# A change to a kernel

A Trainium2 kernel in raw Bass. Each change is traced through the code before it is run; then its result is given, and at the end why.

## The inputs

From the reference program:

~~~python
D_MODEL = 1024
BATCH = 1
SEQ = 512
DEPTH = 1
D_MIX = D_MODEL
D_A = D_MIX // 2
D_B = D_MIX - D_A
HEAD_A = 64
G_A = D_A // HEAD_A
HEAD_B = 64
H_B = D_B // HEAD_B
CHUNK = 128
DECAY_RANK = 64
ICLR_RANK = 64
LN_EPS = 1e-5
GN_EPS = 64e-5
ALPHA = (2 * DEPTH) ** 0.25
BETA = (8 * DEPTH) ** -0.25
N_COLS_A = 3 * D_A
N_COLS_B = 4 * D_B + DECAY_RANK + ICLR_RANK
N_COLS = N_COLS_A + N_COLS_B
DEPTH_2 = 2
CTX_LEN = 256
GRID_W = 64
N_MIXERS = 3
E_BRANCH = 2 * D_MODEL
MLA_HEADS = D_MODEL // 64
MLA_NOPE = 128
MLA_ROPE = 64
MLA_V = 128
MLA_WIDTH = MLA_HEADS * MLA_V
MLA_Q_RANK = D_MODEL // 4
MLA_KV_RANK = D_MODEL // 8
MLA_SPLITS = (MLA_Q_RANK, MLA_Q_RANK + MLA_KV_RANK, MLA_Q_RANK + MLA_KV_RANK + MLA_ROPE)
MLA_IN = MLA_Q_RANK + MLA_KV_RANK + MLA_ROPE + MLA_WIDTH
ROPE_BASE = 10000.0
Q_BLOCK = 128
S5_GROUP = 16
S5_GROUPS = E_BRANCH // S5_GROUP
S5_STATE = 64
S5_CHUNK = 128
DT_MIN = 0.001
DT_MAX = 0.1
CONV_WIDTH = 31
CONV_PAD = CONV_WIDTH // 2
def setup_inputs(seed=0):
    out = dict(first_inputs(seed))
    for name, value in second_inputs(seed + 1).items():
        if name != "x":
            out[name + "_2"] = value
    return out
def setup_inputs(seed=0):
    import zlib
    import numpy as np
    out = dict(_drawn_inputs(seed))
    spreads = {}
    factors = {'b_ada': 3.985,
     'ln_v_g': 8.0,
     'ln_v_b': 8.0,
     'b_spatial': 3.405,
     'w_up': 3.04,
     'k_k': 5.125,
     'k_a': 3.3,
     'gn_g': 7.695,
     'gn_b': 8.0,
     'ln_b': 2.761,
     'c_2': 2.767,
     'ctx_2': 8.0,
     'c_ctx_2': 8.0,
     'b_mod_2': 8.0,
     'mla_w_in_2': 2.946,
     'mla_q_norm_2': 8.0,
     'mla_kv_norm_2': 8.0,
     'mla_w_uq_2': 8.0,
     'mla_w_uk_2': 8.0,
     'mla_w_uv_2': 3.115,
     'mla_w_out_2': 3.155,
     's5_w_in_2': 4.412,
     's5_lam_re_2': 64.0,
     's5_lam_im_2': 64.0,
     's5_log_dt_2': 64.0,
     's5_b_re_2': 64.0,
     's5_b_im_2': 64.0,
     's5_c_re_2': 64.0,
     's5_c_im_2': 64.0,
     's5_d_2': 4.871,
     's5_w_glu_2': 4.421,
     's5_b_glu_2': 51.104,
     's5_w_out_2': 4.358}
    for name, (base, spread) in spreads.items():
        noise = np.random.default_rng([zlib.crc32(name.encode()), seed]).standard_normal(out[name].shape)
        drawn = base * np.exp(spread * noise) if base else spread * noise
        out[name] = __import__('jax').numpy.asarray(drawn.astype(out[name].dtype))
    for name, factor in factors.items():
        out[name] = (out[name] * factor).astype(out[name].dtype)
    return out
~~~

## The kernel

This version passes the check below. Parts that the changes do not touch are left out, as marked.

~~~python
import math
from contextlib import ExitStack
import numpy as np
import concourse.bass as bass
from concourse import mybir
ALU = mybir.AluOpType
ACT = mybir.ActivationFunctionType
AX = mybir.AxisListType
F32 = mybir.dt.float32
F32R = mybir.dt.float32r
P = 128
BANK = 512
D = 1024
KD = D // P
T = 512
# ... lines 16 to 22 left out
CHUNK = 64
# ... lines 24 to 36 left out
GROUPS, STATE, GS = 128, 64, 16
PAIRS = GROUPS // 2
STEP = 8
C_LAT, C_CTX = T // STEP, CTX // STEP
C_ALL = C_CTX + C_LAT
# ... lines 42 to 44 left out
SLOT = KD * P
RING = 6
MASKS = ["ident", "ones", "block_ones", "dup"]
CHUNK_MASKS = ["diag2_lower", "diag2_upper", "incl_upper", "strict_upper",
               "level1", "level2", "level3", "level4", "level5"]
TABLES = {"reset": T, "rope": T, "pick": 8, "rope_halves": T}
# ... lines 51 to 61 left out
def constants():
# ... lines 63 to 76 left out
    masks["strict_upper"] = t < u
    for level in range(1, LEVELS + 1):
        n = 2 ** level
        masks[f"level{level}"] = near(2 * n) & (t // n < u // n)
    out = {k: np.asarray(masks[k], np.float32) for k in MASKS + CHUNK_MASKS}
    out["reset"] = np.tile((np.arange(T) % CHUNK != 0).astype(np.float32), (P, 1))
    pos = np.arange(T, dtype=np.float32)
    inv = (np.float32(10000.0) ** (-np.arange(16, dtype=np.float32) / np.float32(16))).astype(np.float32)
    ang_r = np.floor(pos / 64)[:, None] * inv
    ang_c = (pos % 64)[:, None] * inv
    ang = np.concatenate([ang_r, ang_r, ang_c, ang_c], axis=-1).astype(np.float32)
    sign = np.repeat(np.array([-1, 1, -1, 1], np.float32), 16)
    out["rope"] = np.concatenate([np.cos(ang).T, (np.sin(ang) * sign).T]).astype(np.float32)
    even_odd = lambda a: a.T.reshape(ROPE, 2, 2, P).transpose(2, 0, 1, 3).reshape(P, 2 * P)
    out["rope_halves"] = np.concatenate([even_odd(np.cos(ang)), even_odd(np.sin(ang) * sign)], axis=1).astype(np.float32)
    out["pick"] = ((row // 32 == np.arange(8)[None, :] // 2) & (row % 32 == np.arange(8)[None, :] % 2)).astype(np.float32)
    return np.ascontiguousarray(np.concatenate([out[k] for k in MASKS + CHUNK_MASKS + list(TABLES)], axis=1))
N_MASKS = len(MASKS) * P + len(CHUNK_MASKS) * CHUNK
N_CONST = N_MASKS + sum(TABLES.values())
N_LAGS = 2 * 240
CONST_ROOM = max(N_CONST, len(MASKS) * P + N_LAGS + 8 * C_LAT + 2 * N_B)
FOUR = 4
VECTOR_BATCHES = [[("ada", i) for i in (2 * n, 2 * n + 1, KD + 2 * n, KD + 2 * n + 1)] for n in range(4)]
# ... lines 100 to 107 stand in the diff
    mod1 = [("w_mod_1", i, SLOT, ("mod1", i)) for i in range(3 * KD)]
    out = [("w_out", i, SLOT, ("out", i)) for i in range(KD)]
    s += mod1[:5 * FOUR] + out + mod1[5 * FOUR:]
    s += [("mla_in", i, SLOT, ("mla_in", i)) for i in range(4)]
    s += [("mla_in", i, SLOT, ("mla_in", i)) for i in range(4, 20)]
    s += [("mla_head", i, 768, ("head", i)) for i in range(HEADS)]
    s += [("mla_out", i, SLOT, ("mla_out", i)) for i in range(2 * KD)]
    s += [("s5_in", i, SLOT, ("s5_in", i)) for i in range(2 * KE)]
    s += [("s5_glu", j, SLOT, ("glu", j)) for i in range(KE) for j in (2 * i, 2 * i + 1, 2 * KE + 2 * i, 2 * KE + 2 * i + 1)]
    s += [("s5_out", i, SLOT, ("s5_out", i)) for i in range(2 * KD)]
    return s
class Count:
    def __init__(self, semaphore, table):
        self.semaphore, self.table, self.value = semaphore, table, 0
    def mark(self, *step):
        self.table[step] = (self.semaphore, self.value)
    def up(self, *step):
        self.value += 1
        if step:
            self.mark(*step)
        return self.value
def build(nc, io, known):
    stream = weight_stream()
    slot_of = {key: n for n, (_, _, _, key) in enumerate(stream)}
    memory = ExitStack()
    with memory:
        psum = memory.enter_context(nc.psum_tensor("psum", [P, 8, BANK], F32))
        pe_done = memory.enter_context(nc.semaphore("pe_done"))
        act_done = memory.enter_context(nc.semaphore("act_done"))
        dve_done = memory.enter_context(nc.semaphore("dve_done"))
        pool_done = memory.enter_context(nc.semaphore("pool_done"))
        done = {"pe": pe_done, "act": act_done, "dve": dve_done, "pool": pool_done}
        steps = {}
        pe_count, act_count = Count("pe", steps), Count("act", steps)
        dve_count, pool_count = Count("dve", steps), Count("pool", steps)
        def at(*step):
# ... lines 144 to 149 stand in the diff
        up_loaded = memory.enter_context(nc.semaphore("up_loaded"))
        stored = memory.enter_context(nc.semaphore("stored"))
        slot_loaded = [memory.enter_context(nc.semaphore(f"slot_loaded_{i}")) for i in range(RING)]
        lam_loaded = memory.enter_context(nc.semaphore("lam_loaded"))
        two_semaphores = lambda name: [memory.enter_context(nc.semaphore(f"{name}_{i}")) for i in range(2)]
        c_loaded, c_stored = two_semaphores("c_loaded"), two_semaphores("c_stored")
        b_loaded, b_bar_stored = two_semaphores("b_loaded"), two_semaphores("b_bar_stored")
        table_stored, b_bar_loaded = two_semaphores("table_stored"), two_semaphores("b_bar_loaded")
        b_pow_stored = two_semaphores("b_pow_stored")
        c_pow_ready, b_pow_ready = two_semaphores("c_pow_ready"), two_semaphores("b_pow_ready")
        table_ready, b_bar_ready = two_semaphores("table_ready"), two_semaphores("b_bar_ready")
        u_stored, u_loaded, y_stored = two_semaphores("u_stored"), two_semaphores("u_loaded"), two_semaphores("y_stored")
        y_loaded = [memory.enter_context(nc.semaphore(f"y_loaded_{i}")) for i in range(4)]
        lags_moved = [memory.enter_context(nc.semaphore(f"lags_moved_{i}")) for i in range(4)]
        def sb(stack, name, shape):
            return stack.enter_context(nc.sbuf_tensor(name, [P] + shape, F32))
        ring = sb(memory, "ring", [RING, SLOT])
        const = sb(memory, "const", [CONST_ROOM])
        cols = sb(memory, "cols", [N_COLUMNS])
        xT = sb(memory, "xT", [KD, T])
        eps = sb(memory, "eps", [4])
        misc = sb(memory, "misc", [15 * KD])
        ada = misc[:, 0:3 * KD]
        mods = [misc[:, (3 + 6 * i) * KD:(9 + 6 * i) * KD].rearrange("p (i v) -> p i v", v=2) for i in range(2)]
        def mask(name):
            if name in CHUNK_MASKS:
                n = len(MASKS) * P + CHUNK_MASKS.index(name) * CHUNK
                return const[:, n:n + CHUNK]
            n = MASKS.index(name)
            return const[:, n * P:(n + 1) * P]
        reset = const[:, N_MASKS:N_MASKS + T]
        rope = const[:, N_MASKS + T:N_MASKS + 2 * T]
        pick = const[:, N_MASKS + 2 * T:N_MASKS + 2 * T + 8]
        rope_cos, rope_sin = (const[:, N_MASKS + 2 * T + 8 + i * CTX:N_MASKS + 2 * T + 8 + (i + 1) * CTX] for i in range(2))
        def col(name, i=None):
# ... lines 185 to 190 stand in the diff
        def need_slot(e, key):
            n = slot_of[key]
            e.wait_ge(slot_loaded[n % RING], 16 * (n // RING + 1))
        def bank(n, a=0, b=BANK):
            return psum[:, n, a:b]
        def flat(a, b):
            return psum[:, :, :].rearrange("p b n -> p (b n)")[:, a:b]
        def over(ap, n):
            return ap.unsqueeze(1).broadcast_to([P, n, ap.shape[-1]])
        def along(ap, n):
            return ap.unsqueeze(2).broadcast_to([P, ap.shape[-1], n])
        first = ExitStack()
        rkvg = sb(first, "rkvg", [16, T])
        vectors = sb(first, "vectors", [2, KD, 32])
# ... lines 205 to 211 stand in the diff
                for j, key in enumerate(batch):
                    ins = nc.tensor.matmul(out[32 * j:32 * j + 32, :], vectors[:, min(n // FIRST_MOD, 1), k, :], tile_w(key, k),
                                           start=(k == 0), stop=(k == KD - 1))
            if ks[-1] == KD - 1:
# ... lines 216 to 222 stand in the diff
            pe_count.up("vec", n, "turned")
        def add_rows_dve(dve, n, src):
            layer, part = divmod(n - FIRST_MOD, 6)
            a = FOUR * part
            dst, bias = mods[layer][:, a:a + FOUR, :], along(col(f"b_mod_{layer}")[:, a:a + FOUR], 2)
            dve.wait_ge(*at("vec", n, "turned"))
            src = src.rearrange("p (i v) -> p i v", v=2)
            if part in (2, 3):
                nc.vector.scalar_tensor_tensor(out=dst, in0=src, scalar=1.0, in1=bias, op0=ALU.add, op1=ALU.add).then_inc(dve_done, 1)
            else:
                nc.vector.tensor_tensor(dst, src, bias, ALU.add).then_inc(dve_done, 1)
            dve.wait_ge(dve_done, dve_count.up("vec", n, "added"))
        class LayerNorm:
            def __init__(self, name, z, tokens, sq, stat, gain, shift, eps_col, mean_bank, var_bank):
                self.name, self.z, self.tokens, self.sq, self.stat = name, z, tokens, sq, stat
                self.gain, self.shift, self.eps_col = gain, shift, eps_col
                self.mean_bank, self.var_bank = mean_bank, var_bank
            def sums(self, b):
                return flat(b * BANK + T - self.tokens, b * BANK + T)
            def ones_product(self, b, src, start, stop):
                parts = [(flat(b * BANK, b * BANK + T), self.tokens - T, T)]
                if self.tokens > T:
                    parts = [(flat(b * BANK - CTX, b * BANK), 0, CTX)] + parts
# ... lines 246 to 304 left out
        def phase_end(engine, count, phase):
            count.mark("end", phase, count.semaphore)
            for who in ("pe", "act", "dve", "pool"):
                if who != count.semaphore and known.get(("end", phase, who), ("", 1))[1] > 0:
                    engine.wait_ge(*at("end", phase, who))
        HALF_SLOT = SLOT // 2
# ... lines 311 to 313 left out
        def split_weights(name, buffers, keys, halves=(0, 1)):
            n_buffers = buffers.shape[1]
            units = [(key, hf) for key in keys for hf in range(2)] if len(halves) == 2 else halves
            def source(u):
                key, hf = units[u]
                return slot(key)[:, hf * HALF_SLOT:(hf + 1) * HALF_SLOT]
# ... lines 320 to 327 left out
            def dve_part(dve, u):
# ... lines 329 to 331 left out
                if units[u][1] == 1:
                    dve_count.mark("free", slot_of[units[u][0]])
            def pool_part(pool, u):
# ... lines 335 to 337 left out
                if units[u][1] == 1:
                    pool_count.mark("free", slot_of[units[u][0]])
            def pe_part(pe, u, out, values, first, last):
                pe.wait_ge(*at(name, "rest", u))
                for k in range(UNIT_K):
                    ks = slice(k * P, (k + 1) * P)
                    for n, (w, x) in enumerate(((0, 0), (0, 1), (1, 0))):
                        ins = nc.tensor.matmul(out, rounded(buffer(u, w)[:, ks]), values(x, k),
                                               start=(first and k == 0 and n == 0),
                                               stop=(last and k == UNIT_K - 1 and n == 2))
                ins.then_inc(pe_done, 1)
                pe_count.up(name, "used", u)
            return act_part, dve_part, pool_part, pe_part
        def split_values(split):
            return lambda unit: lambda part, k: rounded(split[:, part, unit * UNIT_K + k, :])
        def split_act(act, name, split, source, k):
            nc.scalar.activation(rounded(split[:, 0, k, :]), source[:, k, :], ACT.Copy).then_inc(act_done, 1)
            act.wait_ge(act_done, act_count.up(name, "rounded", k))
        def split_dve(dve, name, split, source, k):
            dve.wait_ge(*at(name, "rounded", k))
            nc.vector.tensor_tensor(rounded(split[:, 1, k, :]), source[:, k, :], split[:, 0, k, :],
                                    ALU.subtract).then_inc(dve_done, 1)
            dve.wait_ge(dve_done, dve_count.up(name, "rest", k))
        def start_dve(dve):
            for i, v in enumerate((LN_EPS, GN_EPS, NORM_EPS, 1e-12)):
                nc.vector.memset(eps[:, i:i + 1], v).then_inc(dve_done, 1)
                dve.wait_ge(dve_done, dve_count.up())
            dve.wait_ge(small_loaded, 32)
            dve_count.mark("eps")
        hT = sb(first, "hT", [KD, T])
        def vectors_pool(pool):
            nc.gpsimd.memset(vectors[:, :, :, :], 0.0).then_inc(pool_done, 1)
            pool_count.up("vectors_zero")
        def ada_act(act):
            act.wait_ge(small_loaded, 16)
            act.wait_ge(*at("vectors_zero"))
            for dst, name in ((vectors[:, 0, :, 0], "c"), (vectors[:, 1, :, 0], "c_ctx_2"), (vectors[:, 1, :, 1], "c_2")):
                nc.scalar.activation(dst, col(name), ACT.Silu).then_inc(act_done, 1)
                act_count.up("vectors", name)
        def ada_pe(pe):
            pe.wait_ge(*at("vectors", "c"))
            pe.wait_ge(small_loaded, 32)
            for n in range(4):
                rows_pe(pe, n, bank(n, 0, P))
                turn_rows_pe(pe, n, n, bank(4 + n, 0, 8))
        def ada_dve(dve):
            for n in range(4):
                dve.wait_ge(*at("vec", n, "rows"))
                nc.vector.tensor_copy(vec_row[:, n, :], bank(n, 0, P)).then_inc(dve_done, 1)
                dve_count.up("vec", n, "copied")
                shift, scale = (slice(i * KD + 2 * n, i * KD + 2 * n + 2) for i in range(2))
                dve.wait_ge(*at("vec", n, "turned"))
                nc.vector.tensor_tensor(ada[:, shift], bank(4 + n, 0, 4)[:, 0:4:2], col("b_ada")[:, shift],
                                        ALU.add).then_inc(dve_done, 1)
                dve_count.up()
# ... lines 393 to 399 stand in the diff
                    dve_count.up("hT", k)
        wdad = sb(first, "wdad", [T])
        up = sb(first, "up", [D_B])
        gm = ExitStack()
        uT = sb(gm, "uT", [4, T])
        gT = sb(gm, "gT", [4, T])
        vT = sb(gm, "vT", [TT, D_A])
        vsq = sb(gm, "vsq", [TT, D_A])
        vstat = sb(gm, "vstat", [4, 32])
        lnv = sb(gm, "lnv", [2, D_A])
        b_sp = sb(gm, "b_sp", [4, P])
        w_sp = sb(gm, "w_sp", [8, P])
        prev = sb(gm, "prev", [2, T + 1])
        diff = sb(gm, "diff", [T])
        h_split = sb(gm, "h_split", [2, KD, T])
        in_w = sb(gm, "in_w", [4, 2, HALF_SLOT])
        in_w_act, _, in_w_pool, in_w_pe = split_weights("in_w", in_w, [("in", m) for m in IN_ORDER[4:]])
        mixT = hT
        MIXING_JOBS = (16, 18, 20, 22)
        def h_split_act(act):
            for k in range(KD):
                act.wait_ge(*at("hT", k))
                split_act(act, "h_split", h_split, hT, k)
# ... lines 423 to 425 left out
        def project_pe(pe):
            values = split_values(h_split)
            for job, m in enumerate(IN_ORDER):
                b = 1 + job % 5
                if job in MIXING_JOBS:
                    mixing_pe(pe, MIXING_JOBS.index(job))
# ... lines 432 to 437 left out
                if job < 4:
# ... lines 439 to 446 left out
                    pe_count.mark("free", slot_of[("in", m)])
# ... lines 448 to 452 left out
                pe_count.mark("in", "mm", job)
# ... lines 454 to 458 left out
        def project_dve(dve):
# ... lines 460 to 463 left out
            for p in range(W_IN_TILES - FIRST_RAW):
                shift_dve(dve, p)
                if FIRST_RAW + p in MIXING_JOBS:
                    mixing_dve(dve, MIXING_JOBS.index(FIRST_RAW + p))
# ... lines 468 to 480 left out
        def shift_dve(dve, p):
# ... lines 482 to 486 left out
            dst = rkvg[:, i, :] if i < 16 else wdad[:, :]
# ... lines 488 to 538 left out
        def project_one(act, job, m):
# ... lines 540 to 544 left out
            elif m < 8:
# ... lines 546 to 549 left out
                if m == 7:
                    act_count.mark("v_gelu")
            elif m < 12:
                nc.scalar.activation(gT[:, m - 8, :], bank(b), ACT.Silu).then_inc(act_done, 1)
                act.wait_ge(act_done, act_count.up("in", "evac", job))
                act_count.mark("silu_g", m - 8)
            else:
# ... lines 557 to 563 left out
                act_count.mark("raw", p)
# ... lines 565 to 644 left out
        def loop_batches(i):
            return [FIRST_GATE + 3 * i + j for j in range(3)]
        def rwkv_start_dve(dve):
            nc.vector.tensor_scalar(kscale[:, 0, :], col("k_a"), -1.0, 1.0, ALU.mult, ALU.add).then_inc(dve_done, 1)
            dve.wait_ge(dve_done, dve_count.up("kscale"))
        def rwkv_start_act(act):
            nc.scalar.activation(wdad[0:64, :], wdad[0:64, :], ACT.Tanh).then_inc(act_done, 1)
            act.wait_ge(act_done, act_count.up("tanh_wd"))
        def gate_silu_act(act):
            for q in range(NPAIR):
                nc.scalar.activation(rkvg[:, 12 + q, :], rkvg[:, 12 + q, :], ACT.Silu).then_inc(act_done, 1)
                act.wait_ge(act_done, act_count.up("gn", "gate", q))
        def prep_raw_pe(pe, q):
            if q == 0:
                pe.wait_ge(*at("tanh_wd"))
                pe.wait_ge(up_loaded, 16)
                pe.wait_ge(*at("mixed", 3))
            else:
                pe.wait_ge(*at("rw", q - 1, "bonus"))
                pe.wait_ge(*at("rw", q - 1, "tm", TT - 1))
            cs = slice(q * P, (q + 1) * P)
            nc.tensor.matmul(bank(6), up[0:64, cs], wdad[0:64, :], start=True, stop=True).then_inc(pe_done, 1)
            pe_count.up("rw", q, "w_raw")
# ... lines 668 to 673 stand in the diff
            pe_count.up("rw", q, "k_ss")
        def prep_rk_sum_pe(pe, q):
            pe.wait_ge(*at("rw", q, "rk"))
            pe.wait_ge(*at("rw", q, "rate"))
            nc.tensor.matmul(bank(7), mask("block_ones"), tmp[:, :], start=True, stop=True).then_inc(pe_done, 1)
            pe_count.up("rw", q, "rk_sum")
        def prep_turn_pe(pe, q, tt):
            if tt == 0:
                pe.wait_ge(*at("rw", q, "operands"))
                pe.wait_ge(*at("rw", q, "k_norm"))
            elif tt == 1:
                pe.wait_ge(*at("rw", q, "bonus"))
            else:
                pe.wait_ge(*at("rw", q, "tm", tt - 2))
            ts = slice(tt * P, (tt + 1) * P)
            for n, src in enumerate((a_cm[:, ts], be_cm[:, ts], ke_cm[:, ts], rkvg[:, 8 + q, ts])):
                ins = nc.tensor.transpose(bank(6 + tt % 2, n * P, (n + 1) * P), src, mask("ident"))
            ins.then_inc(pe_done, 1)
            pe_count.up("rw", q, "turned", tt)
        def prep_k_sq_act(act, q):
            if q > 0:
                act.wait_ge(*at("rw", q - 1, "AKT"))
            nc.scalar.activation(tmp[:, :], rkvg[:, 4 + q, :], ACT.Square, scale=col("k_k", q)).then_inc(act_done, 1)
# ... lines 697 to 708 left out
            act_count.up("rw", q, "k_scale")
        def prep_norm_act(act, q):
            act.wait_ge(*at("rw", q, "k_ss"))
            nc.scalar.activation(kk[:, :], bank(6), ACT.Sqrt, bias=eps[:, 3:4]).then_inc(act_done, 1)
            act_count.up("rw", q, "k_norm")
        def prep_exp_act(act, q, part):
            act.wait_ge(*at("rw", q, "G"))
            if part == 0:
                nc.scalar.activation(a_cm[:, :], a_cm[:, :], ACT.Exp, scale=DECAY).then_inc(act_done, 1)
                act_count.up()
                nc.scalar.activation(k_cm[:, :], g_cm[:, :], ACT.Exp, scale=-DECAY).then_inc(act_done, 1)
                act.wait_ge(act_done, act_count.up("rw", q, "exp_nG"))
            else:
                nc.scalar.activation(ke_cm[:, :], ke_cm[:, :], ACT.Exp, scale=DECAY).then_inc(act_done, 1)
                act_count.up()
                nc.scalar.activation(g_cm[:, :], g_cm[:, :], ACT.Exp, scale=DECAY).then_inc(act_done, 1)
                act.wait_ge(act_done, act_count.up("rw", q, "exp_G"))
        def prep_tm_act(act, q, tt):
            act.wait_ge(*at("rw", q, "turned", tt))
            if q >= 2 and tt == 0:
                act.wait_ge(*at("rw", q - 2, "y"))
            nc.scalar.activation(tms[q % 2][:, tt, :, :], bank(6 + tt % 2).rearrange("p (n c) -> p n c", n=4),
# ... lines 731 to 736 stand in the diff
        def prep_decays_dve(dve, q):
            nc.vector.tensor_tensor(a_cm[:, :], g_cm[:, :], a_cm[:, :], ALU.subtract).then_inc(dve_done, 1)
            dve_count.up()
            g3 = g_cm[:, :].rearrange("p (c t) -> p c t", t=CHUNK)
            nc.vector.tensor_tensor(ke_cm[:, :].rearrange("p (c t) -> p c t", t=CHUNK),
                                    g3[:, :, CHUNK - 1:CHUNK].broadcast_to([P, NCHUNK, CHUNK]), g3,
                                    ALU.subtract).then_inc(dve_done, 1)
            dve_count.up("rw", q, "G")
        def prep_recip_dve(dve, q, part):
            hs = slice(part * CTX, (part + 1) * CTX)
            dve.wait_ge(*at("rw", q, "k_norm"))
            nc.vector.reciprocal(tmp[:, hs], kk[:, hs]).then_inc(dve_done, 1)
            dve.wait_ge(dve_done, dve_count.up())
        def prep_keys_dve(dve, q):
            k_ = rkvg[:, 4 + q, :]
            nc.vector.scalar_tensor_tensor(out=kk[:, :], in0=k_, scalar=col("k_k", q), in1=tmp[:, :],
                                           op0=ALU.mult, op1=ALU.mult).then_inc(dve_done, 1)
            dve_count.up()
            dve.wait_ge(*at("rw", q, "k_scale"))
            nc.vector.tensor_tensor(k_new[:, :], k_new[:, :], k_, ALU.mult).then_inc(dve_done, 1)
            dve.wait_ge(dve_done, dve_count.up())
        def prep_rk_dve(dve, q):
            nc.vector.scalar_tensor_tensor(out=tmp[:, :], in0=rkvg[:, q, :], scalar=col("r_k", q), in1=k_new[:, :],
# ... lines 760 to 763 left out
        def prep_operands_dve(dve, q, part):
            v = nc.vector
            r_ = rkvg[:, q, :]
# ... lines 767 to 783 left out
        def prep_bonus_dve(dve, q):
            dve.wait_ge(*at("rw", q, "rk_sum"))
            nc.vector.tensor_tensor(rkvg[:, 4 + q, :], bank(7), rkvg[:, 8 + q, :], ALU.mult).then_inc(dve_done, 1)
# ... lines 787 to 792 left out
        def products_pe(pe, q):
# ... lines 794 to 798 left out
            r_ = rkvg[:, q, :]
# ... lines 800 to 963 left out
        def chunk_maps_dve(dve, q):
            v = nc.vector
            dve.wait_ge(*at("rw", q, "r_read"))
            v.tensor_tensor(by_parity(r_read[:, :]), two_banks(0, 0), by_parity(rkvg[:, q, :]), ALU.add).then_inc(dve_done, 1)
# ... lines 968 to 1014 left out
        def y_act_(act, q):
            act.wait_ge(*at("rw", q, "y"))
            nc.scalar.activation(by_parity(rkvg[:, q, :]), two_banks(4, 0), ACT.Copy).then_inc(act_done, 1)
            act.wait_ge(act_done, act_count.up("rw", q, "y_copied"))
        def gn_sum_pe(pe, q):
            pe.wait_ge(*at("rw", q, "y_copied"))
            nc.tensor.matmul(bank(4), mask("block_ones"), rkvg[:, q, :], start=True, stop=True).then_inc(pe_done, 1)
# ... lines 1022 to 1026 left out
        def gn_centre_dve(dve, q):
            y = rkvg[:, q, :]
# ... lines 1029 to 1031 left out
        def gn_sq_act(act, q):
            act.wait_ge(*at("gn", q, "centred"))
            nc.scalar.activation(gn_sq[:, :], rkvg[:, q, :], ACT.Square).then_inc(act_done, 1)
# ... lines 1035 to 1039 left out
        def gn_scale_dve(dve, q):
            y = rkvg[:, q, :]
# ... lines 1042 to 1046 left out
        def gn_gain_act(act, q):
            y = rkvg[:, q, :]
# ... lines 1049 to 1051 left out
        def gn_out_dve(dve, q):
            y = rkvg[:, q, :]
            dve.wait_ge(*at("gn", q, "gained"))
            nc.vector.tensor_tensor(y, y, rkvg[:, 4 + q, :], ALU.add).then_inc(dve_done, 1)
            dve.wait_ge(dve_done, dve_count.up())
            dve.wait_ge(*at("gn", "gate", q))
            nc.vector.tensor_tensor(mixT[:, 4 + q, :], y, rkvg[:, 12 + q, :], ALU.mult).then_inc(dve_done, 1)
            dve.wait_ge(dve_done, dve_count.up("mixT", 4 + q))
        EARLY, LATE = range(0, KD // 2), range(KD // 2, KD)
        def vec_rows_pe(pe, n, ks, *waits):
            for w in waits:
                pe.wait_ge(*at(*w))
            rows_pe(pe, n, vec_bank(n, 0, P), ks)
        def vec_turn_pe(pe, n):
            turn_rows_pe(pe, n, n % 4, vec_bank(n, P, P + 8))
        TAIL_BATCH, NORM_BATCH = len(VECTOR_BATCHES) - 2, len(VECTOR_BATCHES) - 1
# ... lines 1068 to 1073 left out
        def vec_add_dve(dve, n):
# ... lines 1075 to 1078 left out
            a = 2 * KD + FOUR * (n - FIRST_GATE)
            dve.wait_ge(*at("vec", n, "turned"))
            nc.vector.tensor_tensor(ada[:, a:a + FOUR], src[:, 0:8:2], col("b_ada")[:, a:a + FOUR], ALU.add).then_inc(dve_done, 1)
# ... lines 1082 to 1248 left out
        def out_unit_pe(pe, u):
            m, hf = OUT_UNITS[u]
            mix_w_pe(pe, u, bank(m % 4), split_values(mix_split)(hf), hf == 0, hf == 1)
            if hf == 1:
                pe_count.mark("out", m)
# ... lines 1254 to 1326 left out
        def out_dve(dve):
            split_dve(dve, "mix_split", mix_split, mixT, KD - 1)
            for m in range(KD):
                dve.wait_ge(*at("out", m))
                nc.vector.tensor_scalar(xT[:, m, :], xT[:, m, :], ALPHA_1, None, ALU.mult).then_inc(dve_done, 1)
                dve.wait_ge(dve_done, dve_count.up())
                nc.vector.scalar_tensor_tensor(out=xT[:, m, :], in0=bank(m % 4), scalar=ada[:, 2 * KD + m:2 * KD + m + 1],
                                               in1=xT[:, m, :], op0=ALU.mult, op1=ALU.add).then_inc(dve_done, 1)
                dve.wait_ge(dve_done, dve_count.up("residual", m))
                dve_count.mark("ln1", "z", m)
# ... lines 1337 to 1339 left out
        ln1 = LayerNorm("ln1", xT, T, sq, stat, lambda k: col("ln_g", k), lambda k: col("ln_b", k), eps[:, 0:1], 7, 6)
# ... lines 1341 to 1393 left out
        def h2_dve(dve, k):
            dve.wait_ge(*at("ln1", "out", k))
            nc.vector.tensor_scalar(h2[:, k, CTX:TC], xT[:, k, :], mods[0][:, KD + k, 1:2], mods[0][:, k, 1:2],
                                    ALU.mult, ALU.add).then_inc(dve_done, 1)
            dve_count.up("h2", k)
        def ln1_act(act):
            ln1.std_act(act, lambda: vec_copy_act(act, NORM_BATCH))
            for k in range(KD):
                ln1.out_act(act, k, xT[:, k, :], xT[:, k, :])
# ... lines 1403 to 1421 left out
        def ln1_pe(pe):
# ... lines 1423 to 1428 left out
            pe_count.mark("end", "first_block", pe_count.semaphore)
            mla_in_ctx_pe(pe, 2)
            for k in range(KD):
                pe.wait_ge(*at("h2", k))
                for m in range(CTX_AHEAD):
                    o, a, n = parts_of(2 * (m % 3))[1]
                    ins = nc.tensor.matmul(o, tile_w(("mla_in", m), k), h2[:, k, a:a + n], start=(k == 0), stop=(k == KD - 1))
                    if k == KD - 1:
                        ins.then_inc(pe_done, 1)
                        pe_count.up("mla_in", "mm", m)
                        pe_count.mark("free", slot_of[("mla_in", m)])
        def mla_in_pe(pe):
            for m in range(CTX_AHEAD, 20):
# ... lines 1442 to 1450 left out
                pe_count.mark("free", slot_of[("mla_in", m)])
# ... lines 1452 to 1496 left out
        def s5_setup_dve(dve):
# ... lines 1498 to 1507 left out
            dve_count.mark("s5", "exponent")
# ... lines 1509 to 1577 left out
            dve_count.mark("s5", "parameters")
        def tile_cols(m):
            return slice(m * TPD, (m + 1) * TPD)
        def parameter_load(engine, what, m, dst, loaded):
            src = io["bc"][m][:, 2:4, :, :] if what == "c" else io["bc"][m][:, 0:2, :, :]
            engine.dma_start(dst[m % 2].rearrange("p (r t i) -> p r t i", r=2, i=GS), src).then_inc(loaded[m % 2], 16)
        def c_pow_pool(pool):
            for m in range(2):
                parameter_load(pool, "c", m, c_in, c_loaded)
            for m in range(KE):
                pool.wait_ge(*at("s5", "c_pow", m))
                pool.dma_start(io["c_pow"][m], c_pow_out[m % 2]).then_inc(c_stored[m % 2], 16)
# ... lines 1590 to 1610 left out
        def b_bar_pool(pool, m):
            def tt(o, a, b, op, *key):
                nc.gpsimd.tensor_tensor(o, a, b, op).then_inc(pool_done, 1)
                pool.wait_ge(pool_done, pool_count.up(*key))
# ... lines 1615 to 1624 left out
            pool.dma_start(io["b_bar"][m], b_bar_out[m % 2]).then_inc(b_bar_stored[m % 2], 16)
        def table_pool(pool, m):
# ... lines 1627 to 1648 left out
            pool.dma_start(io["table"][m], table_out[m % 2]).then_inc(table_stored[m % 2], 16)
# ... lines 1650 to 1664 left out
        def b_pow_pool(pool):
            for m in range(2):
                pool.dma_start(b_bar_in[m % 2], io["b_bar"][m]).then_inc(b_bar_loaded[m % 2], 16)
            for m in range(KE):
# ... lines 1669 to 1672 left out
                pool.dma_start(io["b_pow"][m], b_pow_out[m % 2]).then_inc(b_pow_stored[m % 2], 16)
                if m + 2 < KE:
                    pool.dma_start(b_bar_in[m % 2], io["b_bar"][m + 2]).then_inc(b_bar_loaded[m % 2], 16)
# ... lines 1676 to 1681 left out
        def b_pow_dve(dve, m, halves=(0, 1)):
            def tt(o, a, b, op, *key):
                nc.vector.tensor_tensor(o, a, b, op).then_inc(dve_done, 1)
                dve.wait_ge(dve_done, dve_count.up(*key))
# ... lines 1686 to 1704 left out
        def mla_in_act(act):
            for m in range(20):
# ... lines 1707 to 1713 left out
                elif m == 2:
                    nc.scalar.activation(ckv[:, :], src, ACT.Copy).then_inc(act_done, 1)
                    act.wait_ge(act_done, act_count.up("mla_in", "evac", m))
                elif m == 3:
# ... lines 1718 to 1788 left out
        def head_pe(pe, h):
# ... lines 1790 to 1836 left out
            def up_values(hh):
                pe.wait_ge(*at("o_lat", hh))
                for o, a, n in parts_of(0):
                    ins = mm(o, slot(("head", hh))[:, 640:768], o_lat[:, a:a + n], start=True, stop=True)
                ins.then_inc(pe_done, 1)
                pe_count.up("up_values", hh)
                pe_count.mark("free", slot_of[("head", hh)])
            def project(hh, what):
                if hh >= HEADS:
                    return
                w = slot(("head", hh))
# ... lines 1848 to 1864 left out
                elif what == "abs":
# ... lines 1866 to 1945 left out
        def proj_act(act, what, h):
# ... lines 1947 to 1952 left out
            elif what == "abs":
# ... lines 1954 to 2026 left out
        def mla_out_pe(pe):
            for m in range(KD):
# ... lines 2029 to 2039 left out
                for i in range(2):
                    pe_count.mark("free", slot_of[("mla_out", 2 * m + i)])
        def mla_out_dve(dve):
            v = nc.vector
            h3_gain_dve(dve)
            for m in range(KD):
# ... lines 2046 to 2049 left out
                for i, (src, (o, a, n)) in enumerate(zip((ctxT, xT), parts_of(2 * (m % 2)))):
# ... lines 2051 to 2055 left out
                dve_count.mark("ln2", "z", m)
# ... lines 2057 to 2072 left out
        eye = const[:, len(MASKS) * P + N_LAGS + 8 * C_LAT:len(MASKS) * P + N_LAGS + 8 * C_LAT + GS]
# ... lines 2074 to 2089 left out
        b_bar = const[:, CONST_ROOM - 2 * N_B:CONST_ROOM].rearrange("p (b r t i) -> p b r t i", b=2, r=2, i=GS)
        x_in = const[:, len(MASKS) * P + N_LAGS:len(MASKS) * P + N_LAGS + 8 * C_LAT].rearrange("p (b d r c) -> p b d r c", b=2, d=2, r=2)
        lags = const[:, len(MASKS) * P:len(MASKS) * P + N_LAGS].rearrange("p (b n) -> p b n", b=2)
# ... lines 2093 to 2111 left out
        def ln2_out_act(act, k):
            ln2.out_act(act, k, xT[:, k, :], h2[:, k, CTX:TC])
# ... lines 2114 to 2142 left out
        def gate_ahead_pe(pe, g, k):
# ... lines 2144 to 2148 left out
            for n, (w, x) in enumerate(((0, 0), (0, 1), (1, 0))):
                ins = nc.tensor.matmul(bank(g), rounded(u_w[:, u % 4, w, kk * P:(kk + 1) * P]), rounded(h3[:, x, k, :, C_CTX:C_ALL]),
                                       start=(k == 0 and n == 0), stop=(k == KD - 1 and n == 2))
            if kk == UNIT_K - 1:
                ins.then_inc(pe_done, 1)
                pe_count.up("u_w", "used", u)
                if k == KD - 1:
                    pe_count.mark("gates_mm", g)
        def u_project_pe(pe, m, k):
# ... lines 2158 to 2167 left out
            for n, (w, x) in enumerate(((0, 0), (0, 1), (1, 0))):
# ... lines 2169 to 2171 left out
            if kk == UNIT_K - 1:
                ins.then_inc(pe_done, 1)
                pe_count.up("u_w", "used", u)
                if k == KD - 1:
                    pe_count.mark("s5", "u_mm", m)
# ... lines 2177 to 2190 left out
        def u_store_sync(sp, m):
# ... lines 2192 to 2194 left out
            sp.dma_start(io["u"][m % 2], u_cm[m % 2][:, :, :].rearrange("p s c -> p (s c)")).then_inc(u_stored[m % 2], 16)
        def u_load_sync(sp, m):
# ... lines 2197 to 2199 left out
            for s in range(STEP):
                src = io["u"][m % 2].rearrange("(g i) (s c) -> i s g c", i=GS, s=STEP)
# ... lines 2202 to 2212 left out
        def lags_pe(pe, m):
# ... lines 2214 to 2219 left out
            for i, (d, lo) in enumerate(((1, 1), (0, 0))):
# ... lines 2221 to 2296 left out
        def state_dve(dve, n):
            v = nc.vector
            m, pair = divmod(n, TILE_PAIRS)
            def tt(o, a, b, op, *key):
                v.tensor_tensor(o, a, b, op).then_inc(dve_done, 1)
                dve.wait_ge(dve_done, dve_count.up(*key))
# ... lines 2303 to 2324 left out
            for d in range(2):
                for ri, op in enumerate((ALU.subtract, ALU.add)):
# ... lines 2327 to 2435 left out
        def y_store_pool(pool, m):
            pool.wait_ge(*at("s5", "yT", m))
            pool.dma_start(io["y"][m], y_out[:, m % 2, :]).then_inc(y_stored[m % 2], 16)
# ... lines 2439 to 2451 left out
        sig = const[:, len(MASKS) * P:len(MASKS) * P + 2 * T].rearrange("p (b t) -> p b t", b=2)
# ... lines 2453 to 2455 left out
        def gates_pe(pe):
            for i in range(GATES_AHEAD, KE):
# ... lines 2458 to 2461 left out
                pe_count.mark("gates_mm", i)
        def h3_latent(unit):
            return lambda part, k: rounded(h3[:, part, unit * UNIT_K + k, :, C_CTX:C_ALL])
        def y_load_pool(pool):
            for j in range(4):
                pool.dma_start(yT[:, 4 * j:4 * j + 4, :], io["y"][4 * j:4 * j + 4].rearrange("m p t -> p m t")).then_inc(y_loaded[j], 16)
# ... lines 2468 to 2495 left out
        def glu_pe(pe):
            for i in range(KE):
# ... lines 2498 to 2502 left out
                for hf in range(2):
# ... lines 2504 to 2506 left out
                    pe_count.mark("glu_mm", i, hf)
# ... lines 2508 to 2550 left out
        def s5_out_pe(pe):
            for m in range(KD):
# ... lines 2553 to 2559 left out
                pe_count.mark("s5_out", m)
# ... lines 2561 to 2583 left out
        def residual3_dve(dve, m):
            z = xT[:, m, :].rearrange("p (c s) -> p c s", s=STEP)
            nc.vector.tensor_scalar(xT[:, m, :], xT[:, m, :], ALPHA_2, None, ALU.mult).then_inc(dve_done, 1)
# ... lines 2587 to 2591 left out
            dve_count.mark("ln3", "z", m)
        ln3 = LayerNorm("ln3", xT, T, sq_3, stat_3, lambda k: col("ln_g_21", k), lambda k: col("ln_b_21", k), eps[:, 2:3], 7, 6)
# ... lines 2594 to 2599 left out
            ln3.var_pe(pe)
        def ln3_act(act):
            ln3.std_act(act)
            for k in range(KD):
                ln3.out_act(act, k, xT[:, k, :], xT[:, k, :])
        def ln3_dve(dve):
            ln3.centre_dve(dve)
            ln3.rate_dve(dve)
            for k in range(KD):
                ln3.scale_dve(dve, k)
        gl.close()
        def b_pow_sync(sp, m):
            sp.dma_start(b_pow[:, m % 2, :, :, :, :].rearrange("p r t s i -> p (r t s i)"), io["b_pow"][m]).then_inc(b_pow_ready[m % 2], 16)
        def c_pow_sync(sp, m):
            sp.dma_start(b_bar[:, m % 2, :, :, :].rearrange("p r t i -> p (r t i)"), io["b_bar"][m]).then_inc(b_bar_ready[m % 2], 16)
            sp.dma_start(c_pow[:, m % 2, :, :, :, :].rearrange("p r t s i -> p (r t s i)"), io["c_pow"][m]).then_inc(c_pow_ready[m % 2], 16)
        def table_sync(sp, m):
            sp.dma_start(table[:, m % 2, :, :, :].rearrange("p r t c -> p (r t c)"), io["table"][m]).then_inc(table_ready[m % 2], 16)
        def output_sync(sp):
            for k in range(KD):
                sp.wait_ge(*at("ln3", "out", k))
                sp.dma_start(io["out"][:, k, :], xT[:, k, :]).then_inc(stored, 16)
            sp.wait_ge(stored, 16 * KD)
# ... lines 2623 to 2635 stand in the diff
                    for e2 in range(2):
                        sp.dma_start(b_sp[64 * e2:64 * e2 + 64, :, :], io["b_sp"][e2].partition_broadcast(64)).then_inc(gmlp_loaded, 16)
                if n == slot_of[("mla_in", 0)]:
                    sp.wait_ge(*at("mixT", KD - 1))
                    sp.dma_start(ctxT[:, :, :], io["ctxT"]).then_inc(ctx_loaded, 16)
                if n == slot_of[("mla_in", 4)]:
                    sp.wait_ge(*at("end", "first_block", "dve"))
                    sp.wait_ge(*at("end", "first_block", "pe"))
                    sp.wait_ge(*at("end", "first_block", "act"))
                    sp.dma_start(lam, io["lam"]).then_inc(lam_loaded, 16)
                if n == slot_of[("mla_out", 8)]:
                    for who in ("pe", "act", "dve", "pool"):
                        sp.wait_ge(*at("end", "heads", who))
                    for tile in range(2):
                        c_pow_sync(sp, tile)
                if n == slot_of[("mla_out", 10)]:
                    for tile in range(2):
                        sp.wait_ge(b_pow_stored[tile], 16)
                        b_pow_sync(sp, tile)
                if n == slot_of[("s5_in", RING - 1)]:
                    sp.wait_ge(*at("s5", "b_pow_stored"))
                    for tile in range(2):
                        table_sync(sp, tile)
                    u_store_sync(sp, 0)
                    u_load_sync(sp, 0)
                tile = n - slot_of[("s5_in", 0)] - RING + 1
                if 0 <= tile < KE:
# ... lines 2663 to 2666 left out
                    sp.dma_start(io["lags"][tile % 2].rearrange("g i n -> (g i) n"), lags[:, tile % 2, :]).then_inc(lags_moved[tile % 2], 16)
# ... lines 2668 to 2672 left out
                    for s in range(STEP):
                        sp.dma_start(lag_m[GS * s:GS * (s + 1), tile % 2, :, :],
                                     io["lags"][tile % 2][:, :, (7 - s) * GS:(7 - s) * GS + P].rearrange("g i n -> i g n")
# ... lines 2676 to 2684 left out
                if n >= RING:
                    sp.wait_ge(*at("free", n - RING))
                sp.dma_start(ring[:, n % RING, 0:floats], io[tensor][i]).then_inc(slot_loaded[n % RING], 16)
# ... lines 2688 to 2808 left out
def lay_out(i):
    o = {"const": constants()}
    o["xT"] = np.ascontiguousarray(i["x"][0].T.reshape(KD, P, T).transpose(1, 0, 2))
# ... lines 2812 to 2825 left out
    o["w_ada"] = tiles(i["w_ada"], KD)
# ... lines 2827 to 2853 left out
OUT_SHAPE = (P, KD, T)
def program(nc, shapes, known):
    io = {name: nc.dram_tensor(f"in_{name}", shape, F32, kind="ExternalInput").ap() for name, shape in shapes.items()}
    io["lags"] = nc.dram_tensor("lags", (2, 8, GS, 240), F32, kind="Internal").ap()
    io["u"] = nc.dram_tensor("u_channels", (2, P, STEP * (C_CTX + C_ALL)), F32, kind="Internal").ap()
    io["y"] = nc.dram_tensor("y_tiles", (KE, P, T), F32, kind="Internal").ap()
    for name, floats in (("c_pow", N_C_POW), ("b_pow", N_B_POW), ("table", N_TABLE), ("b_bar", N_B)):
        io[name] = nc.dram_tensor(f"made_{name}", (KE, P, floats), F32, kind="Internal").ap()
    io["out"] = nc.dram_tensor("outT", OUT_SHAPE, F32, kind="ExternalOutput").ap()
    return build(nc, io, known)
# ... lines 2864 to 2874 left out
~~~

## The check

Each version is built for the chip and then run in the instruction-level simulator with its race detector on. The run must end, and the outputs must be finite and agree with the reference within bounds. A version can fail by a data race, a semaphore race, a deadlock, NaN or inf, wrong values, a read of memory that it has not written, or a refusal by the build. The simulator fills memory that was never written with NaN and refuses most reads of bytes that still belong to an earlier tile.

## Change 1, to the kernel above

~~~diff
--- before.py
+++ after.py
@@ -100,8 +100,10 @@
 VECTOR_BATCHES += [[("ada", 2 * KD + FOUR * n + j) for j in range(FOUR)] for n in range(2)]
 VECTOR_BATCHES += [[(f"mod{layer}", FOUR * n + j) for j in range(FOUR)] for layer in range(2) for n in range(6)]
 FIRST_GATE, FIRST_MOD = 4, 6
+BESIDE_BATCHES = (1, 2)
+BESIDE = {key: j for j, key in enumerate(key for n in BESIDE_BATCHES for key in VECTOR_BATCHES[n])}
 def weight_stream():
-    s = [("w_ada", i, SLOT, key) for batch in VECTOR_BATCHES[:4] for key in batch for i in (key[1],)]
+    s = [("w_ada", i, SLOT, key) for n in (0, 3) for key in VECTOR_BATCHES[n] for i in (key[1],)]
     s += [("w_in", i, SLOT, ("in", i)) for i in IN_ORDER]
     s += [("w_ada", i, SLOT, ("ada", i)) for i in range(2 * KD, 3 * KD)]
     s += [("w_mod_0", i, SLOT, ("mod0", i)) for i in range(3 * KD)]
@@ -144,6 +146,8 @@
             who, count = known.get(step, ("pe", 1))
             return done[who], count
         small_loaded = memory.enter_context(nc.semaphore("small_loaded"))
+        const_loaded = memory.enter_context(nc.semaphore("const_loaded"))
+        beside_loaded = [memory.enter_context(nc.semaphore(f"beside_loaded_{i}")) for i in range(len(BESIDE_BATCHES))]
         x_loaded = memory.enter_context(nc.semaphore("x_loaded"))
         ctx_loaded = memory.enter_context(nc.semaphore("ctx_loaded"))
         gmlp_loaded = memory.enter_context(nc.semaphore("gmlp_loaded"))
@@ -185,6 +189,8 @@
             a, n = COLUMN_AT[name]
             return cols[:, a:a + n] if i is None else cols[:, a + i:a + i + 1]
         def slot(key):
+            if key in BESIDE:
+                return rkvg[:, 2 * BESIDE[key]:2 * BESIDE[key] + 2, :].rearrange("p a t -> p (a t)")
             return ring[:, slot_of[key] % RING, :]
         def tile_w(key, k, width=P):
             return slot(key)[:, k * width:(k + 1) * width]
@@ -205,7 +211,9 @@
         vec_row = sb(first, "vec_row", [4, P])
         def rows_pe(pe, n, out, ks=range(KD)):
             batch = VECTOR_BATCHES[n]
-            if ks[0] == 0:
+            if n in BESIDE_BATCHES:
+                pe.wait_ge(beside_loaded[BESIDE_BATCHES.index(n)], 16 * FOUR)
+            elif ks[0] == 0:
                 for key in batch:
                     need_slot(pe, key)
             for k in ks:
@@ -216,7 +224,8 @@
                 ins.then_inc(pe_done, 1)
                 pe_count.up("vec", n, "rows")
                 for key in batch:
-                    pe_count.mark("free", slot_of[key])
+                    if key not in BESIDE:
+                        pe_count.mark("free", slot_of[key])
         def turn_rows_pe(pe, n, row, out):
             pe.wait_ge(*at("vec", n, "copied"))
             nc.tensor.matmul(out, vec_row[:, row, :], pick, start=True, stop=True).then_inc(pe_done, 1)
@@ -393,7 +402,7 @@
                 nc.vector.scalar_tensor_tensor(out=ada[:, scale], in0=bank(4 + n, 4, 8)[:, 0:4:2], scalar=1.0,
                                                in1=col("b_ada")[:, scale], op0=ALU.add, op1=ALU.add).then_inc(dve_done, 1)
                 dve.wait_ge(dve_done, dve_count.up())
-                dve.wait_ge(x_loaded, 16)
+                dve.wait_ge(x_loaded, 16 * (n + 1))
                 for k in (2 * n, 2 * n + 1):
                     nc.vector.tensor_scalar(hT[:, k, :], xT[:, k, :], ada[:, KD + k:KD + k + 1],
                                             ada[:, k:k + 1], ALU.mult, ALU.add).then_inc(dve_done, 1)
@@ -668,6 +677,8 @@
             nc.tensor.matmul(bank(7), up[64:128, cs], wdad[64:128, :], start=True, stop=True).then_inc(pe_done, 1)
             pe_count.up("rw", q, "a_raw")
         def prep_k_ss_pe(pe, q):
+            if q == 0:
+                pe.wait_ge(const_loaded, 16)
             pe.wait_ge(*at("rw", q, "k_sq"))
             pe.wait_ge(*at("rw", q, "decay_sig"))
             nc.tensor.matmul(bank(6), mask("block_ones"), tmp[:, :], start=True, stop=True).then_inc(pe_done, 1)
@@ -731,6 +742,8 @@
                                  ACT.Copy).then_inc(act_done, 1)
             act_count.up("rw", q, "tm", tt)
         def prep_scan_dve(dve, q):
+            if q == 0:
+                dve.wait_ge(const_loaded, 16)
             dve.wait_ge(*at("rw", q, "decay_sig"))
             nc.vector.tensor_tensor_scan(g_cm[:, :], reset, a_cm[:, :], 0.0, ALU.mult, ALU.add).then_inc(dve_done, 1)
             dve.wait_ge(dve_done, dve_count.up("rw", q, "scanned"))
@@ -2623,13 +2636,23 @@
         block = memory.enter_context(nc.Block())
         @block.sync
         def _(sp):
+            def x_sync(j):
+                sp.dma_start(xT[:, 2 * j:2 * j + 2, :], io["xT"][:, 2 * j:2 * j + 2, :]).then_inc(x_loaded, 16)
             sp.dma_start(cols[:, :], io["cols"]).then_inc(small_loaded, 16)
             for n, (tensor, i, floats, _) in enumerate(stream):
+                if n == 2:
+                    sp.dma_start(pick, io["const"][:, N_MASKS + 2 * T:N_MASKS + 2 * T + 8]).then_inc(small_loaded, 16)
                 if n == FOUR:
-                    sp.wait_ge(small_loaded, 16)
-                    sp.dma_start(const[:, 0:N_CONST], io["const"]).then_inc(small_loaded, 16)
-                    sp.dma_start(xT[:, :, :], io["xT"]).then_inc(x_loaded, 16)
-                if n == 8:
+                    for j, batch in enumerate(BESIDE_BATCHES):
+                        x_sync(j)
+                        for key in VECTOR_BATCHES[batch]:
+                            sp.dma_start(slot(key), io["w_ada"][key[1]]).then_inc(beside_loaded[j], 16)
+                    x_sync(2)
+                if n == 2 * FOUR:
+                    x_sync(3)
+                if n == 2 * FOUR + RING:
+                    sp.dma_start(const[:, 0:N_CONST], io["const"]).then_inc(const_loaded, 16)
+                if n == 2 * FOUR + FOUR:
                     sp.dma_start(lnv[:, :, :], io["lnv"].partition_broadcast(P)).then_inc(gmlp_loaded, 16)
                     sp.dma_start(w_sp[:, :, :], io["w_sp"]).then_inc(gmlp_loaded, 16)
                     sp.dma_start(up[:, :], io["up"]).then_inc(up_loaded, 16)
~~~

### Trace

1. The hunks in order.
 - Stream: `BESIDE_BATCHES = (1, 2)` takes 8 `ada` keys out of the stream, so positions 0-3 are batch 0, 4-7 are batch 3, and 8 on are `w_in`.
 - Semaphores: `const_loaded` and two `beside_loaded` are new.
 - `slot`: a BESIDE key now names two planes of `rkvg`.
 - `rows_pe`: batches 1 and 2 wait on `beside_loaded`, and their `free` marks are skipped.
 - `ada_dve`: the `x_loaded` wait becomes 16, 32, 48, 64.
 - `prep_k_ss_pe` and `prep_scan_dve`: `const_loaded` waits at q = 0.
 - Sync block: `xT` comes in four pieces, `pick` alone at n = 2, the full `const` at n = 14, and the gMLP loads at n = 12. The line `sp.wait_ge(small_loaded, 16)` goes away.

2. Shapes of the side weights. BESIDE numbers 8 keys 0 to 7, and key j takes planes 2j and 2j+1. Plane 15 is the last, and `rkvg` has 16. Two planes are 2 * 512 = 1024 floats, which is SLOT = 8 * 128. `.rearrange("p a t -> p (a t)")` joins contiguous planes, and `tile_w` slices 128 columns for k = 0..7. The access is in bounds.

3. Do those weights arrive before they are read? Each batch has four DMAs on `beside_loaded[j]`, and `pe.wait_ge(beside_loaded[BESIDE_BATCHES.index(n)], 16 * FOUR)` waits for 64, the whole total. No partial value is used, so all four have landed. Closed.

4. Can `rkvg` be overwritten before PE has read it? `shift_dve` writes `rkvg` from DVE. In `ada_dve`, DVE waits `at("vec", n, "turned")` for n = 0..3, and the PE count of that step lies after the rows of the same batch. If `project_dve` follows `ada_dve`, every matmul reading `rkvg` has completed by then. The driver that sets that order is left out; the `hT` values needed by projection come from `ada_dve`, which supports it.

5. Ring and deadlock. Position 6 waits `free` 0 and position 7 `free` 1, both from batch 0. Positions 10 to 13 wait `free` 4 to 7, marked by batch 3. Batch 3 needs positions 4-7 and batches 1 and 2 from `beside_loaded`. The side DMAs are issued at n = 4, before any `free` wait. `x_sync(3)` at n = 8 waits only for batch 0's rows, which need nothing from x. `slot_of` is not asked for a BESIDE key in the changed functions. No cycle appears in these lines.

6. `small_loaded`. SP issues `cols` with +16, then the slots for n = 0 and 1, then `pick` with +16. Nothing waits between the two: n < RING has no `free` wait, and the old `sp.wait_ge(small_loaded, 16)` is deleted. `ada_act` does `act.wait_ge(small_loaded, 16)` and then reads `col("c")` from `cols`. Can 16 be reached without all of `cols`? The Trainium skill's DMA page says that a DMA posts +1 from each engine it uses, that engines finish independently, and that two DMAs in flight on one semaphore can let the wait pass before the first has landed. Early engines of `pick` can supply increments while a slow engine of `cols` is still writing. Sharing the SP queue does not order them across engines. The value 16 can therefore be met by different increments. This is a semaphore race, and the read of `cols` behind it is unprotected. The waits for 32 in `start_dve` and `ada_pe` are totals and are sound.

7. `x_loaded`. `x_sync(0)`, `x_sync(1)` and `x_sync(2)` are issued inside n = 4 with only side-weight DMAs between them and no wait by SP. Each adds 16 to the same semaphore.
 - n = 0: DVE waits for 16 and reads `xT[:, 0:2]`. Increments from the second or third piece can fill the count.
 - n = 1: the wait for 32 has the same fault with pieces 0 to 2.
 - n = 2: the wait for 48 can mix in piece 3. SP issues that after `free` 0 and 1, which prove that batch 0's rows are done and say nothing of x.
 - n = 3: the wait for 64 is the total and is sound.
 So three of the four waits have the fault of step 6. The untouched code waits for full totals or keeps one semaphore per load in flight, for example `beside_loaded` and `c_loaded[m % 2]`.

8. `pick` is written twice. `const[:, 0:N_CONST]` covers columns N_MASKS + 2T to N_MASKS + 2T + 8, which is `pick`. At n = 14 SP has last waited `free` 7 (for n = 13), and the `const` block comes before the wait of n = 14. `free` 7 carries the count of `vec 3 rows`. The matmul in `turn_rows_pe(pe, 3, ...)` comes after that count, once DVE has made `copied`, and reads `pick`. Is it ordered before the `const` DMA? The only wait reaching n = 14 is for the rows, not the turn. The DMA can write `pick` while PE reads it. The bytes are equal, but nothing orders the two accesses, so this is a data race as well.

9. Later readers of `const`. `block_ones` at q = 0 on PE and `reset` on DVE are each preceded by a `const_loaded` wait of 16, with a single DMA on that semaphore. Those are sound. Whether left-out code reads a mask earlier cannot be settled from the printed lines.

10. Operands and space. The `pick` DMA copies [128, 8] into [128, 8]. The side loads fill [128, 1024] from `w_ada` tiles of SLOT floats. No new SBUF buffer is made.

11. Weighing. Steps 6 and 7 give waits which different DMAs' increments can meet; the first, in `ada_act`, stands at the very start of the run. Step 8 gives a data race, met later, when batch 3 is turned. Both follow from missing order and not from one lucky schedule. The forecast is a failure, met first as a semaphore race on `small_loaded` or `x_loaded`, with the data race on `pick` second.

Verdict before the run: it fails with a semaphore race (chance of passing: 4 in 100).

### Result

The version failed with a semaphore race.

~~~text
SemaphoreRace: Activation (I-13376) waits for semaphore $104 small_loaded >= 16, which can be met by SP (I-52) (incremented it to 16) and also by SP (I-55) (incremented it to 32): on hardware the wait may pass after either.
~~~

## Trying a fix

Trace step 6 found the reported race: I-52 is the `cols` load and I-55 the `pick` load, and Activation's wait for `small_loaded` >= 16 stands in `ada_act`. Steps 7 and 8 named the same slip on `x_loaded` and the second write of `pick`; all three are mended here.

~~~diff
--- before.py
+++ after.py
@@ -149,5 +149,5 @@
         const_loaded = memory.enter_context(nc.semaphore("const_loaded"))
         beside_loaded = [memory.enter_context(nc.semaphore(f"beside_loaded_{i}")) for i in range(len(BESIDE_BATCHES))]
-        x_loaded = memory.enter_context(nc.semaphore("x_loaded"))
+        x_loaded = [memory.enter_context(nc.semaphore(f"x_loaded_{i}")) for i in range(4)]
         ctx_loaded = memory.enter_context(nc.semaphore("ctx_loaded"))
         gmlp_loaded = memory.enter_context(nc.semaphore("gmlp_loaded"))
@@ -379,5 +379,5 @@
             pool_count.up("vectors_zero")
         def ada_act(act):
-            act.wait_ge(small_loaded, 16)
+            act.wait_ge(small_loaded, 32)
             act.wait_ge(*at("vectors_zero"))
             for dst, name in ((vectors[:, 0, :, 0], "c"), (vectors[:, 1, :, 0], "c_ctx_2"), (vectors[:, 1, :, 1], "c_2")):
@@ -403,5 +403,5 @@
                                                in1=col("b_ada")[:, scale], op0=ALU.add, op1=ALU.add).then_inc(dve_done, 1)
                 dve.wait_ge(dve_done, dve_count.up())
-                dve.wait_ge(x_loaded, 16 * (n + 1))
+                dve.wait_ge(x_loaded[n], 16)
                 for k in (2 * n, 2 * n + 1):
                     nc.vector.tensor_scalar(hT[:, k, :], xT[:, k, :], ada[:, KD + k:KD + k + 1],
@@ -679,5 +679,5 @@
         def prep_k_ss_pe(pe, q):
             if q == 0:
-                pe.wait_ge(const_loaded, 16)
+                pe.wait_ge(const_loaded, 32)
             pe.wait_ge(*at("rw", q, "k_sq"))
             pe.wait_ge(*at("rw", q, "decay_sig"))
@@ -744,5 +744,5 @@
         def prep_scan_dve(dve, q):
             if q == 0:
-                dve.wait_ge(const_loaded, 16)
+                dve.wait_ge(const_loaded, 32)
             dve.wait_ge(*at("rw", q, "decay_sig"))
             nc.vector.tensor_tensor_scan(g_cm[:, :], reset, a_cm[:, :], 0.0, ALU.mult, ALU.add).then_inc(dve_done, 1)
@@ -2638,5 +2638,5 @@
         def _(sp):
             def x_sync(j):
-                sp.dma_start(xT[:, 2 * j:2 * j + 2, :], io["xT"][:, 2 * j:2 * j + 2, :]).then_inc(x_loaded, 16)
+                sp.dma_start(xT[:, 2 * j:2 * j + 2, :], io["xT"][:, 2 * j:2 * j + 2, :]).then_inc(x_loaded[j], 16)
             sp.dma_start(cols[:, :], io["cols"]).then_inc(small_loaded, 16)
             for n, (tensor, i, floats, _) in enumerate(stream):
@@ -2652,5 +2652,6 @@
                     x_sync(3)
                 if n == 2 * FOUR + RING:
-                    sp.dma_start(const[:, 0:N_CONST], io["const"]).then_inc(const_loaded, 16)
+                    for a, b in ((0, N_MASKS + 2 * T), (N_MASKS + 2 * T + 8, N_CONST)):
+                        sp.dma_start(const[:, a:b], io["const"][:, a:b]).then_inc(const_loaded, 16)
                 if n == 2 * FOUR + FOUR:
                     sp.dma_start(lnv[:, :, :], io["lnv"].partition_broadcast(P)).then_inc(gmlp_loaded, 16)
~~~

Activation now waits for 32, the total of `cols` and `pick`, and both loads precede any SP wait. Each `xT` piece has its own semaphore. The two `const` loads skip the 8 `pick` columns, and both readers wait for their total of 32. Three semaphores are added. The remaining risk is left-out code that uses `x_loaded` by its old form, or reads a mask before the `const_loaded` waits. Chance of passing: 82 in 100.

The patched version passed the check.

The pass confirms that the check accepts waits for the whole of `small_loaded`; the patched version was not run on a chip. The patch cures the fault. `ada_act` gives up overlapping its Silu work with the `pick` load, though it reads only `cols`; `ada_pe` already waited for both. No run tested the `x_loaded` and `const` edits alone, so the faults of steps 7 and 8 remain read from the code.

## Why change 1 failed

The deciding rule is in the Trainium skill's DMA page: the engines of one DMA finish and post their increments independently, so a count below the total of two DMAs in flight does not show that the first has landed.

The passing kernel had the same wait for 16. There `sp.wait_ge(small_loaded, 16)` stood before the second DMA, so `cols` had landed first; change 1 deleted it.

On a chip the wait could pass with part of `cols` unwritten, so Silu could read stale bytes. The skill page supports that harm; not run.

The trace in hindsight. Step 6 decided it: it names the semaphore and the wait that the message reports, and the missing SP wait that the diff shows.

Step 7 is false in one place: "The untouched code waits for full totals or keeps one semaphore per load in flight, for example `beside_loaded`". `beside_loaded` is added by change 1, and the untouched `ada_act` waits for 16 of a total of 32.

Step 4 leans on left-out lines for the driver order, as it says. The failing run stopped at its first fault, so steps 7 and 8 are not shown by it. The patched version has neither pattern: each `xT` piece has its own semaphore, and `const` is loaded in two parts that skip `pick` and add 32 in all to `const_loaded`, for which both printed readers wait.

To carry over. When a change deletes an issuing queue's wait between two DMAs on one semaphore, or splits one load into several on it, check every wait below the total for increments a later DMA could supply. Give each load in flight its own semaphore, wait for the total of those that share one, or order the later load after the wait or after the increments that it counts.
